# A change to a kernel

A Trainium2 kernel in Tile for eight cores. Each change is traced through the code before it is run; then its result is given, and at the end why.

## The inputs

From the reference program:

~~~python
D_MODEL = 1024
BATCH = 1
SEQ = 512
DEPTH = 1
PLE_DIM = 256
MOBA_HEADS = 8
MOBA_HEAD_DIM = D_MODEL // 16
MOBA_WIDTH = MOBA_HEADS * MOBA_HEAD_DIM
MOBA_BLOCK = 256
MOBA_TOPK = 3
MOBA_Q_CHUNK = 64
RET_HEADS = 4
RET_HEAD_DIM = D_MODEL // 8
RET_WIDTH = RET_HEADS * RET_HEAD_DIM
RET_CHUNK = 256
MIX_WIDTH = MOBA_WIDTH + RET_WIDTH
IN_PROJ_WIDTH = 3 * MOBA_WIDTH + 4 * RET_WIDTH
SEQ_PAD_MULTIPLE = 256
D_FF = 2816
CONV_WIDTH = 3
RMS_EPS = 1e-6
GN_EPS = 1e-5
kernel_name = "hymba_moba_retnet_convffn_ple"
_drawn_inputs = setup_float32
def setup_float32(seed: int = 0) -> dict:
    key = jax.random.key(0)
    ks = jax.random.split(key, 17)
    f32 = jnp.float32
    def nrm(k, shape, scale):
        return jax.random.normal(k, shape, f32) * scale
    def gain(k, shape):
        return 1.0 + 0.02 * jax.random.normal(k, shape, f32)
    return {
        "x": nrm(ks[0], (BATCH, SEQ, D_MODEL), 1.0),
        "p": nrm(ks[1], (DEPTH, BATCH, SEQ, PLE_DIM), 1.0),
        "attn_norm": gain(ks[2], (DEPTH, D_MODEL)),
        "w_in": nrm(ks[3], (DEPTH, D_MODEL, IN_PROJ_WIDTH), D_MODEL ** -0.5),
        "ret_norm": gain(ks[4], (DEPTH, RET_WIDTH)),
        "w_out": nrm(ks[5], (DEPTH, MIX_WIDTH, D_MODEL), MIX_WIDTH ** -0.5),
        "ffn_norm": gain(ks[6], (DEPTH, D_MODEL)),
        "w_up": nrm(ks[7], (DEPTH, D_MODEL, D_FF), D_MODEL ** -0.5),
        "w_gate": nrm(ks[8], (DEPTH, D_MODEL, D_FF), D_MODEL ** -0.5),
        "conv_w": nrm(ks[9], (DEPTH, CONV_WIDTH, D_FF), CONV_WIDTH ** -0.5),
        "conv_b": nrm(ks[10], (DEPTH, D_FF), 0.01),
        "w_down": nrm(ks[11], (DEPTH, D_FF, D_MODEL), D_FF ** -0.5),
        "ple_norm": gain(ks[12], (DEPTH, D_MODEL)),
        "w_ple": nrm(ks[13], (DEPTH, PLE_DIM, D_MODEL), PLE_DIM ** -0.5),
        "w_ple_gate": nrm(ks[14], (DEPTH, D_MODEL, D_MODEL), D_MODEL ** -0.5),
        "final_norm": gain(ks[15], (D_MODEL,)),
    }
def setup_float32(seed=0):
    import zlib
    import numpy as np
    out = dict(_drawn_inputs(seed))
    spreads = {}
    factors = {'attn_norm': 3.098,
     'ret_norm': 7.192,
     'ffn_norm': 10.718,
     'conv_b': 31.787,
     'ple_norm': 200.0,
     'final_norm': 23.374,
     'p': 6.569,
     'w_ple': 6.536,
     'w_ple_gate': 8.0}
    for name, (base, spread) in spreads.items():
        noise = np.random.default_rng([zlib.crc32(name.encode()), seed]).standard_normal(out[name].shape)
        drawn = base * np.exp(spread * noise) if base else spread * noise
        out[name] = __import__('jax').numpy.asarray(drawn.astype(out[name].dtype))
    for name, factor in factors.items():
        out[name] = (out[name] * factor).astype(out[name].dtype)
    return out
def setup_inputs():
    return {k: jnp.asarray(v).astype(jnp.bfloat16) for k, v in setup_float32(0).items()}
~~~

## The kernel

This version passes the check below.

~~~python
import math
import numpy as np
from concourse import mybir, bass
ALL = ("core_a", "core_b", "hbm")
F32, F16, BF = mybir.dt.float32, mybir.dt.float16, mybir.dt.bfloat16
I32 = mybir.dt.int32
ACT = mybir.ActivationFunctionType
ALU = mybir.AluOpType
AX = mybir.AxisListType
ENG = mybir.EngineType
S, D, NC = 512, 1024, 8
NH = 2
T = S // NH
RC = T // NC
NR = NH * RC
FF = 2816 // NC
MT = ((0, 128), (128, 128), (256, 96))
GROUP = [list(range(8))]
def input_shard_spec():
    return {
        "w_out": (None, None, ALL),
        "w_up": (None, None, ALL),
        "w_gate": (None, None, ALL),
        "w_down": (None, ALL, None),
        "conv_w": (None, None, ALL),
        "conv_b": (None, ALL),
    }
def kernel(tc, ins, outs):
    nc = tc.nc
    V, A, G, PE, SP = nc.vector, nc.scalar, nc.gpsimd, nc.tensor, nc.sync
    out = outs[0]
    x = ins["x"][0]
    w_in = ins["w_in"][0]
    head = np.zeros((8, 128, 2), np.float32)
    for c in range(8):
        head[c, :, 0] = 2.0 ** -(c + 1)
        head[c, :, 1] = math.log1p(-(2.0 ** (-5 - c // 2)))
    head_d = nc.inline_tensor(head, name="head_consts")
    stack = []
    def enter(cm):
        stack.append(cm)
        return cm.__enter__()
    sb = enter(tc.tile_pool(name="sb", bufs=1))
    wk = enter(tc.tile_pool(name="wk", bufs=2))
    pq = enter(tc.tile_pool(name="pq", bufs=8, space=bass.MemoryType.PSUM))
    def psum(shape, dt=F32):
        return pq.tile(shape, dt, name="p")
    pid = SP.partition_id()
    enter(tc.manual_schedule(engines={ENG.PE, ENG.Activation, ENG.DVE, ENG.SP}))
    xx2 = [sb.tile([128, 2, D], BF, name=f"x{i}", tag=f"big{i}") for i in range(2)]
    xt = [xx2[i // 2][:, i % 2, :] for i in range(4)]
    A.preload_act_table_set("natural_log_exp_and_others")
    va = sb.tile([8, 128], BF, name="va")
    A.dma_start(out=va[:], in_=ins["attn_norm"][0].rearrange("(k p) -> k p", p=128))
    for i in range(4):
        (SP, A)[i // 2].dma_start(out=xt[i], in_=x[128 * i:128 * i + 128, :])
    vec = sb.tile([16, 128], BF, name="vec")
    for j, src in enumerate((ins["ple_norm"][0], ins["final_norm"])):
        A.dma_start(out=vec[8 * j:8 * j + 8, :], in_=src.rearrange("(k p) -> k p", p=128))
    headc = sb.tile([128, 2], F32, name="headc")
    SP.dma_start(out=headc[:], in_=head_d[bass.ds(pid, 1), :, :].rearrange("a p c -> (a p) c"))
    def wcols(dst, off, n):
        return SP.dma_start(out=dst, in_=w_in[:, bass.ds(off, n)].rearrange("(k p) c -> p k c", p=128))
    pair = (pid // 2) * 128
    own = pid * 64
    oth = (pid // 2) * 256 + 64 - pid * 64
    wmqk = sb.tile([128, 8, 128], BF, name="wmqk")
    wrqk = sb.tile([128, 8, 256], BF, name="wrqk")
    wv = sb.tile([128, 8, 256], BF, name="wv")
    wcols(wmqk[:, :, 0:64], own, 64)
    wcols(wmqk[:, :, 64:128], own + 512, 64)
    wcols(wrqk[:, :, 0:128], pair + 1536, 128)
    wcols(wrqk[:, :, 128:256], pair + 2048, 128)
    wcols(wv[:, :, 0:64], own + 1024, 64)
    wcols(wv[:, :, 64:128], own + 2560, 64)
    wcols(wv[:, :, 128:192], oth + 2560, 64)
    wcols(wv[:, :, 192:256], own + 3072, 64)
    gret = sb.tile([128, 1], BF, name="gret")
    SP.dma_start(out=gret[64:128, :], in_=ins["ret_norm"][0, bass.ds(own, 64)].rearrange("(p o) -> p o", o=1))
    fno = sb.tile([128, 1], BF, name="fno")
    SP.dma_start(out=fno[:], in_=ins["ffn_norm"][0, bass.ds(pid * 128, 128)].rearrange("(p o) -> p o", o=1))
    wo = sb.tile([128, 8, 128], BF, name="wo")
    for p0 in (0, 64):
        SP.dma_start(out=wo[p0:p0 + 64], in_=ins["w_out"][0, 8 * p0:8 * p0 + 512, :].rearrange("(r p) n -> p r n", p=64))
    xr = sb.tile([128, 4, 128], BF, name="xr")
    SP.dma_start(out=xr[:], in_=x[:, bass.ds(pid * 128, 128)].rearrange("(i p) c -> p i c", p=128))
    cvr = sb.tile([4, FF], BF, name="cvr")
    SP.dma_start(out=cvr[0:3, :], in_=ins["conv_w"][0])
    SP.dma_start(out=cvr[3:4, :], in_=ins["conv_b"][:, :])
    wu = sb.tile([128, 8, FF], BF, name="wu")
    wg = sb.tile([128, 8, FF], BF, name="wg")
    for q in range(2):
        SP.dma_start(out=wu[:, 4 * q:4 * q + 4, :],
                     in_=ins["w_up"][0, 512 * q:512 * q + 512, :].rearrange("(k p) c -> p k c", p=128))
    def sp_after(anchor, **kw):
        d = SP.dma_start(**kw)
        tc.add_manual_dep(d.ins, anchor.ins.name,
                          mybir.DependencyInfo(mybir.DependencyClass.Sync, mybir.DependencyReason.DATA),
                          reason="load order")
    def load_wg(anchor):
        for q in range(2):
            sp_after(anchor, out=wg[:, 4 * q:4 * q + 4, :],
                     in_=ins["w_gate"][0, 512 * q:512 * q + 512, :].rearrange("(k p) c -> p k c", p=128))
    wd = sb.tile([128, 3, D], BF, name="wd")
    po = sb.tile([NR, 256], BF, name="po")
    wp = sb.tile([128, 2, D], BF, name="wp")
    wpg = sb.tile([128, 8, D], BF, name="wpg")
    def load_rest(anchor):
        sp_after(anchor, out=wd[:, 0:2, :], in_=ins["w_down"][0, 0:256, :].rearrange("(k p) n -> p k n", p=128))
        sp_after(anchor, out=wd[0:96, 2, :], in_=ins["w_down"][0, 256:352, :])
        for h in range(NH):
            sp_after(anchor, out=po[RC * h:RC * h + RC, :], in_=ins["p"][0, 0, bass.ds(pid * RC + T * h, RC), :])
        sp_after(anchor, out=wp[:], in_=ins["w_ple"][0].rearrange("(k p) n -> p k n", p=128))
        for q in range(4):
            sp_after(anchor, out=wpg[:, 2 * q:2 * q + 2, :],
                     in_=ins["w_ple_gate"][0, 256 * q:256 * q + 256, :].rearrange("(k p) n -> p k n", p=128))
    wrm = sb.tile([128, 512], BF, name="wrm")
    V.memset(wrm[:], 0.0)
    ones16 = sb.tile([128, 128], F16, name="ones16")
    V.memset(ones16[:], 1.0)
    id16 = sb.tile([128, 128], F16, name="id16")
    G.affine_select(id16[:], ones16[:], [[-1, 128]], ALU.is_equal, 0.0, base=0, channel_multiplier=1)
    idb = sb.tile([128, 128], BF, name="idb")
    V.tensor_copy(idb[:], id16[:])
    onesb = sb.tile([128, 128], BF, name="onesb")
    V.memset(onesb[:], 1.0)
    cst = sb.tile([128, 5], F32, name="cst")
    V.memset(cst[:, 0:1], 1e-6)
    V.memset(cst[:, 1:2], 1e-5)
    V.memset(cst[:, 2:3], -0.5 * math.log(128.0))
    V.memset(cst[:, 3:5], -0.5)
    eps6, eps5, lns = cst[:, 0:1], cst[:, 1:2], cst[:, 2:3]
    diff = sb.tile([128, 512], F32, name="diff", tag="big2")
    G.iota(diff[:], [[1, 512]], base=0, channel_multiplier=-1, allow_small_or_imprecise_dtypes=True)
    ones32 = sb.tile([128, 128], F32, name="ones32")
    V.memset(ones32[:], 1.0)
    id32 = sb.tile([128, 128], F32, name="id32")
    V.tensor_copy(id32[:], id16[:])
    def warm(n, cols=512):
        ps = psum([128, 512])
        for _ in range(n):
            PE.matmul(ps[:, 0:cols], wrm[:, 0:128], wrm[:, 0:cols], start=True, stop=True)
    gT = sb.tile([128, 32], F32, name="gT")
    def load_gains():
        gps = psum([128, 8], BF)
        PE.transpose(gps[:], va[:], idb[0:8, 0:8])
        V.tensor_copy(gT[:, 0:8], gps[:])
    def load_gains2():
        gps = psum([128, 16], BF)
        PE.transpose(gps[:], vec[:], idb[0:16, 0:16])
        V.tensor_copy(gT[:, 16:32], gps[:])
    def gbc(j, n=RC):
        return gT[:, 8 * j:8 * j + 8].unsqueeze(2).to_broadcast([128, 8, n])
    decay = sb.tile([128, 512], F32, name="decay")
    alibi = sb.tile([128, 512], F16, name="alibi")
    def tables_act():
        dect = sb.tile([128, 512], F32, name="dect", tag="big3")
        A.activation(dect[:], diff[:], ACT.Exp, scale=headc[:, 1:2], bias=lns)
        G.affine_select(decay[:], dect[:], [[1, 512]], ALU.is_ge, 0.0, base=0, channel_multiplier=-1)
    def tables_dve():
        alt = sb.tile([128, 512], F16, name="alt")
        V.tensor_scalar(alt[:], diff[:], -384.0, headc[:, 0:1], ALU.add, ALU.mult)
        G.affine_select(alibi[:], alt[:], [[-1, 512]], ALU.is_ge, -60000.0, base=384, channel_multiplier=1)
    cw = sb.tile([128, 3, 4], F32, name="cw")
    def conv_consts():
        cps = psum([128, 3, 4], BF)
        for m, (c0, cn) in enumerate(MT):
            PE.transpose(cps[0:cn, m, :], cvr[:, c0:c0 + cn], idb[0:4, 0:4])
        V.tensor_copy(cw[:, 0:2, :], cps[:, 0:2, :])
        V.tensor_copy(cw[0:96, 2, :], cps[0:96, 2, :])
    hT = sb.tile([128, 8, S], F16, name="hT")
    rs1 = sb.tile([128, 4], F32, name="rs1")
    ss1 = sb.tile([128, 4], F32, name="ss1")
    def norm_sq(i, eng):
        junk = wk.tile([128, D], BF, name="junk")
        if eng is A:
            A.activation(junk[:], xt[i], ACT.Square, scale=1.0 / 32, accum_out=ss1[:, i:i + 1])
        else:
            V.scalar_tensor_tensor(junk[:], xt[i], 1.0 / D, xt[i], ALU.mult, ALU.mult,
                                   accum_out=ss1[:, i:i + 1])
    def norm_rs(i):
        A.activation(rs1[:, i:i + 1], ss1[:, i:i + 1], ACT.Ln, bias=eps6)
        A.activation(rs1[:, i:i + 1], rs1[:, i:i + 1], ACT.Exp, scale=-0.5)
    nps = {}
    ndg = {}
    def norm_dg(i):
        dg = sb.tile([128, 128], F16, name=f"dg{i}")
        A.activation(dg[:], id16[:], ACT.Copy, scale=rs1[:, i:i + 1])
        ndg[i] = dg
    def norm_mm(i):
        dg = ndg[i]
        for kk in range(2):
            ps = psum([128, 4, 128])
            for k in range(4):
                kc = 4 * kk + k
                PE.matmul(ps[:, k, :], xt[i][:, 128 * kc:128 * kc + 128], dg[:], start=True, stop=True)
            nps[i, kk] = ps
    def norm_ev(i, kk, eng):
        ps = nps[i, kk]
        if eng is V:
            V.tensor_tensor(hT[:, 4 * kk:4 * kk + 4, 128 * i:128 * i + 128], ps[:],
                            gT[:, 4 * kk:4 * kk + 4].unsqueeze(2).to_broadcast([128, 4, 128]), ALU.mult)
        else:
            for k in range(4 * kk, 4 * kk + 4):
                A.activation(hT[:, k, 128 * i:128 * i + 128], ps[:, k - 4 * kk, :], ACT.Copy, scale=gT[:, k:k + 1])
    xrT = sb.tile([128, S], F32, name="xrT")
    peT = sb.tile([128, 8, NR], F32, name="peT")
    fnf = sb.tile([128, 1], F32, name="fnf")
    def own_cols():
        ps = psum([128, 4, 128], BF)
        for i in range(4):
            PE.transpose(ps[:, i, :], xr[:, i, :], idb[:])
        A.activation(xrT[:], ps[:].rearrange("p i c -> p (i c)"), ACT.Copy)
        V.tensor_copy(fnf[:], fno[:])
    def ple_part():
        ps = psum([128, 2, NR], BF)
        for k in range(2):
            PE.transpose(ps[:, k, :], po[:, 128 * k:128 * k + 128], idb[0:NR, 0:NR])
        pT = sb.tile([128, 2, NR], BF, name="pT")
        V.tensor_copy(pT[:], ps[:])
        ps2 = psum([128, 8, NR])
        for m in range(8):
            for k in range(2):
                PE.matmul(ps2[:, m, :], wp[:, k, 128 * m:128 * m + 128], pT[:, k, :], start=(k == 0), stop=(k == 1))
        A.activation(peT[:], ps2[:], ACT.Copy, scale=0.5)
    qT = sb.tile([64, S], F16, name="qT")
    kT = sb.tile([64, S], F16, name="kT")
    rqT = sb.tile([128, S], F16, name="rqT")
    rkT = sb.tile([128, S], F16, name="rkT")
    vvh = [sb.tile([128, 2, 192], F16, name=f"vv{h}") for h in range(NH)]
    vv = [vvh[i // 2][:, i % 2, :] for i in range(4)]
    def hs(h):
        return slice(T * h, T * h + T)
    pqk, pr_, = {}, {}
    def qk_mm(h):
        ps = psum([128, T])
        for k in range(8):
            PE.matmul(ps[:], wmqk[:, k, :], hT[:, k, hs(h)], start=(k == 0), stop=(k == 7))
        pqk[h] = ps
    def qk_ev(h):
        A.activation(qT[:, hs(h)], pqk[h][0:64, :], ACT.Copy, scale=0.125)
        V.tensor_copy(kT[:, hs(h)], pqk[h][64:128, :])
    def r_mm(h, j):
        ps = psum([128, T])
        for k in range(8):
            PE.matmul(ps[:], wrqk[:, k, 128 * j:128 * j + 128], hT[:, k, hs(h)], start=(k == 0), stop=(k == 7))
        pr_[h, j] = ps
    def r_ev(h, j, eng):
        dst = (rqT, rkT)[j]
        if eng is A:
            A.activation(dst[:, hs(h)], pr_[h, j][:], ACT.Copy)
        else:
            V.tensor_copy(dst[:, hs(h)], pr_[h, j][:])
    pvs, sgs = {}, {}
    def v_mm(h):
        ps = psum([128, 2, 256])
        for ii in range(2):
            i = 2 * h + ii
            for k in range(8):
                PE.matmul(ps[:, ii, :], hT[:, k, 128 * i:128 * i + 128], wv[:, k, :], start=(k == 0), stop=(k == 7))
        pvs[h] = ps
    def v_ev(h):
        A.activation(vvh[h][:], pvs[h][:, :, 0:192], ACT.Copy)
    def g_act(h):
        e = sb.tile([128, 2, 64], F32, name=f"sge{h}")
        sgs[h] = e
        A.activation(e[:], pvs[h][:, :, 192:256], ACT.Exp, scale=-1.0)
        A.activation(e[:], e[:], ACT.Ln, bias=1.0)
        A.activation(e[:], e[:], ACT.Exp, scale=-1.0)
    def g_ev(h):
        V.tensor_tensor(sgs[h][:], sgs[h][:], pvs[h][:, :, 192:256], ALU.mult)
    mixT = [sb.tile([128, 8, RC], F16, name=f"mixT{h}") for h in range(NH)]
    def mixcols(h, p0, ii, n=128):
        return mixT[h][p0:p0 + 64].rearrange("p s r -> p (s r)")[:, 128 * ii:128 * ii + n]
    prs, dgl, ptp = {}, {}, {}
    scs, lls = {}, {}
    def sc_mm(i):
        n = 128 * (i + 1)
        sc = psum([128, 512])
        PE.matmul(sc[:, 0:n], id16[:], alibi[:, 384 - 128 * i:512], start=True, stop=False)
        PE.matmul(sc[:, 0:n], qT[:, 128 * i:128 * i + 128], kT[:, 0:n], start=False, stop=True)
        scs[i] = sc
    def sc_exp(i):
        n = 128 * (i + 1)
        sc = scs[i]
        nm = sb.tile([128, 1], F32, name=f"nm{i}")
        V.tensor_reduce(nm[:], sc[:, 0:n], AX.X, ALU.max, negate=True)
        pr = sb.tile([128, n], F16, name=f"pr{i}")
        l = sb.tile([128, 1], F32, name=f"l{i}")
        A.activation(pr[:], sc[:, 0:n], ACT.Exp, bias=nm[:], accum_out=l[:])
        prs[i], lls[i] = pr, l
    def sc_dg(i):
        rl = sb.tile([128, 1], F32, name=f"rl{i}")
        V.reciprocal(rl[:], lls[i][:])
        dg = sb.tile([128, 128], F16, name=f"dgl{i}")
        A.activation(dg[:], id16[:], ACT.Copy, scale=rl[:])
        dgl[i] = dg
    def moba_t(i, eng):
        n = 128 * (i + 1)
        pt = psum([128, 512])
        for j in range(i + 1):
            PE.matmul(pt[:, 128 * j:128 * j + 128], prs[i][:, 128 * j:128 * j + 128], dgl[i][:], start=True, stop=True)
        pts = sb.tile([128, n], F16, name=f"pts{i}")
        if eng is A:
            A.activation(pts[:], pt[:, 0:n], ACT.Copy)
        else:
            V.tensor_copy(pts[:], pt[:, 0:n])
        ptp[i] = pts
    mos = {}
    def mo_mm(h):
        o = psum([64, T])
        for ii in range(2):
            i = 2 * h + ii
            for j in range(i + 1):
                PE.matmul(o[:, 128 * ii:128 * ii + 128], vv[j][:, 0:64], ptp[i][:, 128 * j:128 * j + 128],
                          start=(j == 0), stop=(j == i))
        mos[h] = o
    def mo_ev(h):
        A.activation(mixcols(h, 0, 0, T), mos[h][:], ACT.Copy)
    stt = {}
    def ret_s(h):
        for j in range(2 * (h + 1)):
            q0 = max(T * h, 128 * j)
            w = T * h + T - q0
            ps = psum([128, T])
            PE.matmul(ps[:, 0:w], rkT[:, 128 * j:128 * j + 128], rqT[:, q0:q0 + w], start=True, stop=True)
            st = sb.tile([128, w], F16, name=f"st{h}{j}")
            stt[h, j] = (st, q0)
            V.tensor_tensor(st[:], ps[:, 0:w], decay[:, q0 - 128 * j:q0 - 128 * j + w], ALU.mult)
    ons = {}
    ops = {}
    def ret_o(h):
        o = psum([128, 2, 128])
        for ii in range(2):
            i = 2 * h + ii
            for j in range(i + 1):
                st, q0 = stt[h, j]
                c = 128 * i - q0
                PE.matmul(o[:, ii, :], st[:, c:c + 128], vv[j][:, 64:192], start=(j == 0), stop=(j == i))
        ops[h] = o
    def ret_gn(h):
        o = ops[h]
        ba = wk.tile([128, 2, 2], F32, name="ba")
        bs = wk.tile([128, 2, 6], F32, name="bs")
        for ii in range(2):
            V.bn_stats(bs[:, ii, :], o[:, ii, :])
        for ii in range(2):
            V.bn_aggr(ba[:, ii, :], bs[:, ii, :])
        rs = wk.tile([128, 2], F32, name="grs")
        A.activation(rs[:], ba[:, :, 1], ACT.Ln, bias=eps5)
        A.activation(rs[:], rs[:], ACT.Exp, scale=-0.5)
        on = sb.tile([128, 2, 64], F32, name=f"on{h}")
        for ii in range(2):
            V.tensor_scalar(on[:, ii, :], o[:, ii, 0:64], ba[:, ii, 0:1], rs[:, ii:ii + 1], ALU.subtract, ALU.mult)
        og = sb.tile([128, 2, 64], F16, name=f"og{h}")
        V.tensor_tensor(og[:], on[:], sgs[h][:], ALU.mult)
        ons[h] = og
    def ret_t(h):
        tp = psum([128, T], F16)
        for ii in range(2):
            PE.transpose(tp[64:128, 128 * ii:128 * ii + 128], ons[h][:, ii, :], id16[:])
        return V.tensor_scalar(mixcols(h, 64, 0, T), tp[64:128, :], gretf[64:128, :], None, ALU.mult)
    def rsqrt_dve(ps, eps, mul=1.0):
        xx = wk.tile([128, RC], F32, name="nx")
        V.tensor_scalar(xx[:], ps, 1.0 / D, eps, ALU.mult, ALU.add)
        sh = wk.tile([128, RC], I32, name="nsh")
        V.tensor_scalar(sh[:], xx[:].bitcast(I32), 1, None, ALU.logical_shift_right)
        y = wk.tile([128, RC], F32, name="ny")
        V.tensor_scalar(y[:].bitcast(I32), sh[:], -1.0, float(0x5F3759DF), ALU.mult, ALU.add)
        a = wk.tile([128, RC], F32, name="na")
        for _ in range(2):
            V.tensor_tensor(a[:], y[:], y[:], ALU.mult)
            V.scalar_tensor_tensor(a[:], a[:], -0.5, xx[:], ALU.mult, ALU.mult)
            V.scalar_tensor_tensor(y[:], a[:], 1.5, y[:], ALU.add, ALU.mult)
        return y
    def bc(t):
        return t[:].unsqueeze(1).to_broadcast([128, 8, RC])
    def sumsq(src):
        sq = wk.tile([128, 8, RC], BF, name="sq")
        A.activation(sq[:], src, ACT.Square)
        ps = psum([128, RC])
        for m in range(8):
            PE.matmul(ps[:], onesb[:], sq[:, m, :], start=(m == 0), stop=(m == 7))
        return ps
    def gather(dst, src, stream, **kw):
        with tc.collective(replica_groups=GROUP, shared_outs=[dst], sems=1, stream=stream) as cc:
            inc = cc.remote_dma_broadcast_einops(dst, src, remote_sem=cc.sems[0], **kw)
            cc.wait_inc(cc.sems[0], inc, acquire=[dst])
    hA, mixR = {}, {}
    x2o, rdg, part, rsb = {}, {}, {}, {}
    ssA = {}
    def attn_send(h):
        mixR[h] = sb.tile([128, 8, T], F16, name=f"mixR{h}")
        gather(mixR[h][:], mixT[h][:].rearrange("p s r -> p (s r)"), f"m{h}", repeat="R P F -> S P R F")
    pao, sqs = {}, {}
    def ao_mm(h):
        ps = psum([128, T])
        for r in range(8):
            PE.matmul(ps[:], wo[:, r, :], mixR[h][:, r, :], start=(r == 0), stop=(r == 7))
        pao[h] = ps
    def attn_out(h):
        x2 = sb.tile([128, T], F32, name=f"x2o{h}")
        x2o[h] = x2
        V.tensor_tensor(x2[:], pao[h][:], xrT[:, hs(h)], ALU.add)
        sq = wk.tile([128, T], BF, name="sqo")
        A.activation(sq[:], x2[:], ACT.Square)
        h2 = sb.tile([128, T], F16, name=f"h2{h}")
        V.tensor_scalar(h2[:], x2[:], fnf[:], None, ALU.mult)
        hA[h] = sb.tile([128, 8, T], F16, name=f"hA{h}")
        gather(hA[h][:], h2[:], f"g{h}", repeat="R P F -> S P R F")
        sqs[h] = sq
    def ao_ss(h):
        sq, x2 = sqs[h], x2o[h]
        ss = psum([128, 2])
        for t in range(2):
            PE.matmul(ss[:, t:t + 1], sq[:, 128 * t:128 * t + 128], onesb[:, 0:1], start=True, stop=True)
        so = sb.tile([128, 2], F32, name=f"so{h}")
        V.tensor_copy(so[:], ss[:])
        ssA[h] = sb.tile([128, 8, 2], F32, name=f"ssA{h}")
        gather(ssA[h][:], so[:], f"s{h}", repeat="R P F -> S P R F")
        part[h] = sb.tile([128, 8, 9, RC], BF, name=f"part{h}", tag=f"big{h}")
        A.activation(part[h][:, :, 8, :].bitcast(F16), x2[:].rearrange("p (s r) -> p s r", s=8), ACT.Copy)
    def rows_dg(h):
        s2 = sb.tile([128, 2], F32, name=f"s2{h}")
        V.tensor_reduce(s2[:], ssA[h][:].rearrange("p r t -> p t r"), AX.X, ALU.add)
        G.tensor_scalar(s2[:], s2[:], 1.0 / D, 1e-6, ALU.mult, ALU.add)
        r2 = sb.tile([128, 2], F32, name=f"r2{h}")
        G.tensor_tensor(r2[:], s2[:], cst[:, 3:5], ALU.pow)
        dg = sb.tile([128, 2, 128], F32, name=f"dgr{h}")
        for t in range(2):
            V.tensor_scalar(dg[:, t, :], id32[:], r2[:, t:t + 1], None, ALU.mult)
        rdg[h] = dg
    def rows_bc(h):
        ps = psum([128, T])
        PE.matmul(ps[:], ones32[:], rdg[h][:].rearrange("p t c -> p (t c)"), start=True, stop=True)
        rsb[h] = sb.tile([128, T], F32, name=f"rsb{h}")
        A.activation(rsb[h][:], ps[:], ACT.Copy)
    act, fps = {}, {}
    up = [sb.tile([128, S + 2], F32, name=f"u{m}") for m in range(3)]
    for m in range(3):
        G.memset(up[m][:, 0:2], 0.0)
    def ffn_mm(h, m):
        c0, cn = MT[m]
        ps = psum([128, 2, T])
        fps[h, m] = ps
        for j, w in enumerate((wu, wg)):
            for k in range(8):
                mm = PE.matmul(ps[0:cn, j, :], w[:, k, c0:c0 + cn], hA[h][:, k, :], start=(k == 0), stop=(k == 7))
        return mm
    fg, fc = {}, {}
    def act_a(h, m):
        c0, cn = MT[m]
        ps, u, t = fps[h, m], up[m], T * h
        V.tensor_tensor(u[0:cn, t + 2:t + T + 2], ps[0:cn, 0, :], rsb[h][0:cn], ALU.mult)
        c = wk.tile([128, T], F32, name="cv")
        A.activation(c[0:cn], u[0:cn, t + 2:t + T + 2], ACT.Identity, scale=cw[0:cn, m, 2:3], bias=cw[0:cn, m, 3:4])
        gs = wk.tile([128, T], F16, name="gs")
        V.tensor_tensor(gs[0:cn], ps[0:cn, 1, :], rsb[h][0:cn], ALU.mult)
        fg[h, m], fc[h, m] = gs, c
    def act_b(h, m):
        c0, cn = MT[m]
        c, u, t = fc[h, m], up[m], T * h
        V.scalar_tensor_tensor(c[0:cn], u[0:cn, t + 1:t + T + 1], cw[0:cn, m, 1:2], c[0:cn], ALU.mult, ALU.add)
        V.scalar_tensor_tensor(c[0:cn], u[0:cn, t:t + T], cw[0:cn, m, 0:1], c[0:cn], ALU.mult, ALU.add)
        ge = wk.tile([128, T], F16, name="ge")
        A.activation(ge[0:cn], c[0:cn], ACT.Gelu_apprx_tanh)
        fc[h, m] = ge
    def act_c(h, m):
        c0, cn = MT[m]
        a = sb.tile([128, T], BF, name=f"act{h}{m}")
        act[h, m] = a
        V.tensor_tensor(a[0:cn], fc[h, m][0:cn], fg[h, m][0:cn], ALU.mult)
    def down(h, mp):
        ps = psum([128, 2, T])
        for j in range(2):
            m = 2 * mp + j
            for k, (c0, cn) in enumerate(MT):
                PE.matmul(ps[:, j, :], wd[0:cn, k, 128 * m:128 * m + 128], act[h, k][0:cn], start=(k == 0), stop=(k == 2))
        for j in range(2):
            m = 2 * mp + j
            dst = part[h][:, :, m, :]
            src = ps[:, j, :].rearrange("p (s r) -> p s r", s=8)
            if m % 8 in (1, 3, 5, 7):
                V.tensor_copy(dst, src)
            else:
                A.activation(dst, src, ACT.Copy)
    ts = {}
    def tail_send(h):
        rcv = sb.tile([128, 8, 9 * RC], BF, name=f"rcv{h}")
        ts["rcv", h] = rcv
        gather(rcv[:], part[h][:].rearrange("p s m r -> p s (m r)"), f"r{h}", rearrange="R P S F -> S P R F")
    def tail_acc(h):
        rcv = ts["rcv", h]
        ps = psum([128, 8 * RC])
        for r in range(8):
            PE.matmul(ps[:], idb[:], rcv[:, r, 0:8 * RC], start=(r == 0), stop=(r == 7))
        x3 = sb.tile([128, 8, RC], F32, name=f"x3{h}")
        V.tensor_tensor(x3[:], ps[:].rearrange("p (m r) -> p m r", m=8),
                        rcv[:, :, 8 * RC:].bitcast(F16), ALU.add)
        x3h = sb.tile([128, 8, RC], F16, name=f"x3h{h}")
        V.scalar_tensor_tensor(x3h[:], x3[:], 1.0 / 16, gbc(2), ALU.mult, ALU.mult)
        ts["x3", h], ts["x3h", h] = x3, x3h
    def tail_z(h):
        x3, x3h = ts["x3", h], ts["x3h", h]
        ss = sumsq(x3[:])
        z = [psum([128, 4, RC]) for _ in range(2)]
        for m in range(8):
            for k in range(8):
                PE.matmul(z[m // 4][:, m % 4, :], wpg[:, k, 128 * m:128 * m + 128], x3h[:, k, :],
                          start=(k == 0), stop=(k == 7))
        rs = rsqrt_dve(ss[:], 1e-6)
        x4 = sb.tile([128, 8, RC], F32, name=f"x4{h}")
        rb = rs[:].unsqueeze(1).to_broadcast([128, 4, RC])
        for a in range(2):
            v = x4[:, 4 * a:4 * a + 4, :]
            V.tensor_tensor(v, z[a][:], rb, ALU.mult)
            A.activation(v, v, ACT.Tanh, scale=8.0)
        for a in range(2):
            v = x4[:, 4 * a:4 * a + 4, :]
            V.scalar_tensor_tensor(v, v, 1.0, peT[:, 4 * a:4 * a + 4, RC * h:RC * h + RC], ALU.add, ALU.mult)
        sq = sb.tile([128, 8, RC], BF, name=f"sqy{h}")
        for a in range(2):
            v = x4[:, 4 * a:4 * a + 4, :]
            V.tensor_tensor(v, v, x3[:, 4 * a:4 * a + 4, :], ALU.add)
            A.activation(sq[:, 4 * a:4 * a + 4, :], v, ACT.Square)
        ts["x4", h], ts["sq", h] = x4, sq
    def tail_y(h):
        x4 = ts["x4", h]
        sq = ts["sq", h]
        ss = psum([RC, 1])
        for m in range(8):
            PE.matmul(ss[:], sq[:, m, :], onesb[:, 0:1], start=(m == 0), stop=(m == 7))
        xg = wk.tile([128, 8, RC], BF, name="xgy")
        V.tensor_tensor(xg[:], x4[:], gbc(3), ALU.mult)
        tp = psum([RC, 8, 128], BF)
        for m in range(8):
            PE.transpose(tp[:, m, :], xg[:, m, :], idb[:])
        rs = rsqrt_rows(ss[:], h)
        y = sb.tile([RC, D], BF, name=f"y{h}", tag=f"big{2 + h}")
        V.tensor_scalar(y[:, 0:512], tp[:, 0:4, :].rearrange("p m c -> p (m c)"), rs[:], None, ALU.mult)
        A.activation(y[:, 512:1024], tp[:, 4:8, :].rearrange("p m c -> p (m c)"), ACT.Copy, scale=rs[:])
        yall = sb.tile([RC, 8, D], BF, name=f"yall{h}")
        gather(yall[:], y[:], f"y{h}", repeat="R P F -> S P R F")
        SP.dma_start(out=out[0, T * h:T * h + T, :].rearrange("(s r) n -> r s n", s=8), in_=yall[:])
    def rsqrt_rows(ps, h):
        t = wk.tile([RC, 4], F32, name="nr")
        if h == 1:
            V.tensor_scalar(t[:, 0:1], ps, 1.0 / D, 1e-6, ALU.mult, ALU.add)
            r = wk.tile([RC, 1], F32, name="nrr")
            G.tensor_tensor(r[:], t[:, 0:1], cst[0:RC, 3:4], ALU.pow)
            return r
        xx, y, a = t[:, 0:1], t[:, 1:2], t[:, 2:3]
        sh = wk.tile([RC, 1], I32, name="nrs")
        V.tensor_scalar(xx, ps, 1.0 / D, 1e-6, ALU.mult, ALU.add)
        V.tensor_scalar(sh[:], xx.bitcast(I32), 1, None, ALU.logical_shift_right)
        V.tensor_scalar(y.bitcast(I32), sh[:], -1.0, float(0x5F3759DF), ALU.mult, ALU.add)
        for _ in range(2):
            V.tensor_tensor(a, y, y, ALU.mult)
            V.scalar_tensor_tensor(a, a, -0.5, xx, ALU.mult, ALU.mult)
            V.scalar_tensor_tensor(y, a, 1.5, y, ALU.add, ALU.mult)
        r = wk.tile([RC, 1], F32, name="nrr")
        V.tensor_copy(r[:], y)
        return r
    warm(10)
    norm_sq(0, A)
    norm_sq(1, V)
    norm_rs(0)
    norm_dg(0)
    load_gains()
    norm_rs(1)
    norm_dg(1)
    norm_mm(0)
    warm(1)
    norm_ev(0, 0, V)
    norm_ev(0, 1, V)
    norm_sq(2, A)
    norm_sq(3, V)
    norm_rs(2)
    norm_dg(2)
    norm_mm(1)
    warm(3)
    norm_rs(3)
    norm_dg(3)
    norm_ev(1, 0, V)
    norm_ev(1, 1, V)
    norm_mm(2)
    tables_dve()
    qk_mm(0)
    norm_ev(2, 0, V)
    norm_ev(2, 1, A)
    qk_ev(0)
    norm_mm(3)
    sc_mm(0)
    sc_mm(1)
    norm_ev(3, 0, V)
    norm_ev(3, 1, A)
    qk_mm(1)
    sc_exp(0)
    sc_exp(1)
    qk_ev(1)
    tables_act()
    r_mm(0, 0)
    r_mm(0, 1)
    sc_mm(2)
    sc_mm(3)
    sc_dg(0)
    sc_dg(1)
    r_ev(0, 0, A)
    r_ev(0, 1, V)
    sc_exp(2)
    sc_exp(3)
    ret_s(0)
    moba_t(0, V)
    moba_t(1, V)
    v_mm(0)
    gretf = sb.tile([128, 1], F32, name="gretf")
    V.tensor_copy(gretf[64:128, :], gret[64:128, :])
    v_ev(0)
    g_act(0)
    g_ev(0)
    ret_o(0)
    mo_mm(0)
    r_mm(1, 0)
    r_mm(1, 1)
    ret_gn(0)
    mo_ev(0)
    mixed = ret_t(0)
    attn_send(0)
    load_wg(mixed)
    sc_dg(2)
    sc_dg(3)
    r_ev(1, 0, A)
    r_ev(1, 1, V)
    own_cols()
    v_mm(1)
    ret_s(1)
    moba_t(2, A)
    moba_t(3, A)
    ao_mm(0)
    v_ev(1)
    attn_out(0)
    g_act(1)
    ret_o(1)
    mo_mm(1)
    conv_consts()
    load_gains2()
    g_ev(1)
    ao_ss(0)
    ret_gn(1)
    mo_ev(1)
    warm(3)
    ret_t(1)
    attn_send(1)
    warm(3)
    rows_dg(0)
    ffn_mm(0, 0)
    rows_bc(0)
    ao_mm(1)
    attn_out(1)
    A.preload_act_table_set("gelu_apprx_tanh_and_others")
    ffn_mm(0, 1)
    act_a(0, 0)
    act_b(0, 0)
    ao_ss(1)
    ffn_mm(0, 2)
    act_a(0, 1)
    act_c(0, 0)
    act_b(0, 1)
    rows_dg(1)
    load_rest(ffn_mm(1, 0))
    rows_bc(1)
    act_a(0, 2)
    act_c(0, 1)
    act_b(0, 2)
    ffn_mm(1, 1)
    act_a(1, 0)
    act_c(0, 2)
    act_b(1, 0)
    down(0, 0)
    down(0, 1)
    down(0, 2)
    act_a(1, 1)
    act_c(1, 0)
    down(0, 3)
    tail_send(0)
    ffn_mm(1, 2)
    act_b(1, 1)
    act_a(1, 2)
    act_c(1, 1)
    act_b(1, 2)
    ple_part()
    act_c(1, 2)
    tail_acc(0)
    for mp in range(4):
        down(1, mp)
    tail_send(1)
    tail_z(0)
    tail_y(0)
    warm(3)
    tail_acc(1)
    tail_z(1)
    tail_y(1)
    for cm in reversed(stack):
        cm.__exit__(None, None, None)
~~~

## The check

Each version is built for the chip and then run in the instruction-level simulator with its race detector on. The run must end, and the outputs must be finite and agree with the reference within bounds. A version can fail by a data race, a semaphore race, a deadlock, NaN or inf, wrong values, a read of memory that it has not written, or a refusal by the build. The simulator fills memory that was never written with NaN and refuses most reads of bytes that still belong to an earlier tile. Tile gives a tile its slot at its first write; tiles of one tag take their slots in the order in which the code first writes them, while other ready work may be reordered; a deadlock over slots is found when the kernel is built. The race detector takes semaphore waits and drains, with what follows from them, as order. Queue order serves between TensorE's matmuls and transposes, except in the row-tile case below; on another engine it does not order a compute instruction's write after an earlier compute instruction's read, whatever the distance. It also counts as data races, when nothing orders them, two engines on one PSUM bank and 32-partition quadrant, reads included; two matmuls from different row tiles of one tiling mode into one bank and quadrant; and two Pool instructions in which different Q7 cores both read or both write the same 16 partitions, the cores being counted from each operand's start partition. A wait on an engine's compute instruction covers its earlier compute instructions. Most reads of SBUF or PSUM bytes last written under another tensor's name are refused, padding included.

## Change 1, to the kernel above

~~~diff
--- before.py
+++ after.py
@@ -97,17 +97,17 @@
         tc.add_manual_dep(d.ins, anchor.ins.name,
                           mybir.DependencyInfo(mybir.DependencyClass.Sync, mybir.DependencyReason.DATA),
                           reason="load order")
-    def load_wg(anchor):
-        for q in range(2):
-            sp_after(anchor, out=wg[:, 4 * q:4 * q + 4, :],
+    for q in range(2):
+        SP.dma_start(out=wg[:, 4 * q:4 * q + 4, :],
                      in_=ins["w_gate"][0, 512 * q:512 * q + 512, :].rearrange("(k p) c -> p k c", p=128))
     wd = sb.tile([128, 3, D], BF, name="wd")
     po = sb.tile([NR, 256], BF, name="po")
     wp = sb.tile([128, 2, D], BF, name="wp")
     wpg = sb.tile([128, 8, D], BF, name="wpg")
-    def load_rest(anchor):
+    def load_wd(anchor):
         sp_after(anchor, out=wd[:, 0:2, :], in_=ins["w_down"][0, 0:256, :].rearrange("(k p) n -> p k n", p=128))
         sp_after(anchor, out=wd[0:96, 2, :], in_=ins["w_down"][0, 256:352, :])
+    def load_rest(anchor):
         for h in range(NH):
             sp_after(anchor, out=po[RC * h:RC * h + RC, :], in_=ins["p"][0, 0, bass.ds(pid * RC + T * h, RC), :])
         sp_after(anchor, out=wp[:], in_=ins["w_ple"][0].rearrange("(k p) n -> p k n", p=128))
@@ -422,10 +422,14 @@
         A.activation(part[h][:, :, 8, :].bitcast(F16), x2[:].rearrange("p (s r) -> p s r", s=8), ACT.Copy)
     def rows_dg(h):
         s2 = sb.tile([128, 2], F32, name=f"s2{h}")
+        rdg["s2", h] = s2
         V.tensor_reduce(s2[:], ssA[h][:].rearrange("p r t -> p t r"), AX.X, ALU.add)
         G.tensor_scalar(s2[:], s2[:], 1.0 / D, 1e-6, ALU.mult, ALU.add)
         r2 = sb.tile([128, 2], F32, name=f"r2{h}")
         G.tensor_tensor(r2[:], s2[:], cst[:, 3:5], ALU.pow)
+        rdg["r2", h] = r2
+    def rows_dg2(h):
+        r2 = rdg["r2", h]
         dg = sb.tile([128, 2, 128], F32, name=f"dgr{h}")
         for t in range(2):
             V.tensor_scalar(dg[:, t, :], id32[:], r2[:, t:t + 1], None, ALU.mult)
@@ -452,9 +456,9 @@
         c0, cn = MT[m]
         ps, u, t = fps[h, m], up[m], T * h
         V.tensor_tensor(u[0:cn, t + 2:t + T + 2], ps[0:cn, 0, :], rsb[h][0:cn], ALU.mult)
-        c = wk.tile([128, T], F32, name="cv")
+        c = sb.tile([128, T], F32, name=f"cv{h}{m}", tag=f"cv{m}")
         A.activation(c[0:cn], u[0:cn, t + 2:t + T + 2], ACT.Identity, scale=cw[0:cn, m, 2:3], bias=cw[0:cn, m, 3:4])
-        gs = wk.tile([128, T], F16, name="gs")
+        gs = sb.tile([128, T], F16, name=f"gs{h}{m}", tag=f"gs{m}")
         V.tensor_tensor(gs[0:cn], ps[0:cn, 1, :], rsb[h][0:cn], ALU.mult)
         fg[h, m], fc[h, m] = gs, c
     def act_b(h, m):
@@ -462,7 +466,7 @@
         c, u, t = fc[h, m], up[m], T * h
         V.scalar_tensor_tensor(c[0:cn], u[0:cn, t + 1:t + T + 1], cw[0:cn, m, 1:2], c[0:cn], ALU.mult, ALU.add)
         V.scalar_tensor_tensor(c[0:cn], u[0:cn, t:t + T], cw[0:cn, m, 0:1], c[0:cn], ALU.mult, ALU.add)
-        ge = wk.tile([128, T], F16, name="ge")
+        ge = sb.tile([128, T], F16, name=f"ge{h}{m}", tag=f"ge{m}")
         A.activation(ge[0:cn], c[0:cn], ACT.Gelu_apprx_tanh)
         fc[h, m] = ge
     def act_c(h, m):
@@ -480,7 +484,7 @@
             m = 2 * mp + j
             dst = part[h][:, :, m, :]
             src = ps[:, j, :].rearrange("p (s r) -> p s r", s=8)
-            if m % 8 in (1, 3, 5, 7):
+            if m in (1, 4, 7):
                 V.tensor_copy(dst, src)
             else:
                 A.activation(dst, src, ACT.Copy)
@@ -494,21 +498,27 @@
         ps = psum([128, 8 * RC])
         for r in range(8):
             PE.matmul(ps[:], idb[:], rcv[:, r, 0:8 * RC], start=(r == 0), stop=(r == 7))
+        ts["acc", h] = ps
+    def tail_x3(h):
+        rcv = ts["rcv", h]
         x3 = sb.tile([128, 8, RC], F32, name=f"x3{h}")
-        V.tensor_tensor(x3[:], ps[:].rearrange("p (m r) -> p m r", m=8),
+        V.tensor_tensor(x3[:], ts["acc", h][:].rearrange("p (m r) -> p m r", m=8),
                         rcv[:, :, 8 * RC:].bitcast(F16), ALU.add)
         x3h = sb.tile([128, 8, RC], F16, name=f"x3h{h}")
         V.scalar_tensor_tensor(x3h[:], x3[:], 1.0 / 16, gbc(2), ALU.mult, ALU.mult)
         ts["x3", h], ts["x3h", h] = x3, x3h
-    def tail_z(h):
+    def tail_zmm(h):
         x3, x3h = ts["x3", h], ts["x3h", h]
-        ss = sumsq(x3[:])
+        ts["ssz", h] = sumsq(x3[:])
         z = [psum([128, 4, RC]) for _ in range(2)]
         for m in range(8):
             for k in range(8):
                 PE.matmul(z[m // 4][:, m % 4, :], wpg[:, k, 128 * m:128 * m + 128], x3h[:, k, :],
                           start=(k == 0), stop=(k == 7))
-        rs = rsqrt_dve(ss[:], 1e-6)
+        ts["z", h] = z
+    def tail_z(h):
+        x3, z = ts["x3", h], ts["z", h]
+        rs = rsqrt_dve(ts["ssz", h][:], 1e-6)
         x4 = sb.tile([128, 8, RC], F32, name=f"x4{h}")
         rb = rs[:].unsqueeze(1).to_broadcast([128, 4, RC])
         for a in range(2):
@@ -574,123 +584,126 @@
     norm_ev(0, 0, V)
     norm_ev(0, 1, V)
     norm_sq(2, A)
-    norm_sq(3, V)
     norm_rs(2)
     norm_dg(2)
     norm_mm(1)
-    warm(3)
+    warm(2)
+    norm_ev(1, 0, V)
+    norm_ev(1, 1, V)
+    norm_sq(3, A)
+    tables_dve()
+    qk_mm(0)
+    qk_ev(0)
     norm_rs(3)
     norm_dg(3)
-    norm_ev(1, 0, V)
-    norm_ev(1, 1, V)
     norm_mm(2)
-    tables_dve()
-    qk_mm(0)
-    norm_ev(2, 0, V)
-    norm_ev(2, 1, A)
-    qk_ev(0)
-    norm_mm(3)
     sc_mm(0)
     sc_mm(1)
-    norm_ev(3, 0, V)
-    norm_ev(3, 1, A)
-    qk_mm(1)
+    norm_ev(2, 0, V)
     sc_exp(0)
     sc_exp(1)
-    qk_ev(1)
     tables_act()
     r_mm(0, 0)
     r_mm(0, 1)
-    sc_mm(2)
-    sc_mm(3)
     sc_dg(0)
     sc_dg(1)
+    norm_ev(2, 1, V)
     r_ev(0, 0, A)
     r_ev(0, 1, V)
-    sc_exp(2)
-    sc_exp(3)
+    norm_mm(3)
+    moba_t(0, V)
     ret_s(0)
-    moba_t(0, V)
     moba_t(1, V)
     v_mm(0)
+    norm_ev(3, 0, V)
+    norm_ev(3, 1, A)
     gretf = sb.tile([128, 1], F32, name="gretf")
     V.tensor_copy(gretf[64:128, :], gret[64:128, :])
     v_ev(0)
     g_act(0)
-    g_ev(0)
     ret_o(0)
     mo_mm(0)
-    r_mm(1, 0)
-    r_mm(1, 1)
+    qk_mm(1)
+    g_ev(0)
     ret_gn(0)
     mo_ev(0)
     mixed = ret_t(0)
     attn_send(0)
-    load_wg(mixed)
+    load_wd(mixed)
+    qk_ev(1)
+    r_mm(1, 0)
+    sc_mm(2)
+    sc_mm(3)
+    sc_exp(2)
+    sc_exp(3)
+    r_mm(1, 1)
+    r_ev(1, 0, A)
+    r_ev(1, 1, V)
     sc_dg(2)
     sc_dg(3)
-    r_ev(1, 0, A)
-    r_ev(1, 1, V)
     own_cols()
     v_mm(1)
     ret_s(1)
-    moba_t(2, A)
-    moba_t(3, A)
     ao_mm(0)
     v_ev(1)
     attn_out(0)
+    ao_ss(0)
+    moba_t(2, A)
+    moba_t(3, A)
     g_act(1)
     ret_o(1)
     mo_mm(1)
     conv_consts()
     load_gains2()
     g_ev(1)
-    ao_ss(0)
     ret_gn(1)
     mo_ev(1)
-    warm(3)
+    A.preload_act_table_set("gelu_apprx_tanh_and_others")
+    rows_dg(0)
+    warm(4)
     ret_t(1)
     attn_send(1)
-    warm(3)
-    rows_dg(0)
+    rows_dg2(0)
     ffn_mm(0, 0)
     rows_bc(0)
+    ffn_mm(0, 1)
+    act_a(0, 0)
+    act_a(0, 1)
+    act_b(0, 0)
     ao_mm(1)
     attn_out(1)
-    A.preload_act_table_set("gelu_apprx_tanh_and_others")
-    ffn_mm(0, 1)
-    act_a(0, 0)
-    act_b(0, 0)
+    ffn_mm(0, 2)
     ao_ss(1)
-    ffn_mm(0, 2)
-    act_a(0, 1)
+    act_a(0, 2)
+    act_b(0, 1)
     act_c(0, 0)
-    act_b(0, 1)
+    act_b(0, 2)
+    act_c(0, 1)
     rows_dg(1)
+    act_c(0, 2)
+    rows_dg2(1)
     load_rest(ffn_mm(1, 0))
     rows_bc(1)
-    act_a(0, 2)
-    act_c(0, 1)
-    act_b(0, 2)
-    ffn_mm(1, 1)
     act_a(1, 0)
-    act_c(0, 2)
-    act_b(1, 0)
     down(0, 0)
     down(0, 1)
     down(0, 2)
-    act_a(1, 1)
-    act_c(1, 0)
     down(0, 3)
     tail_send(0)
+    ffn_mm(1, 1)
+    act_a(1, 1)
+    act_b(1, 0)
     ffn_mm(1, 2)
+    ple_part()
+    act_a(1, 2)
     act_b(1, 1)
-    act_a(1, 2)
+    act_c(1, 0)
     act_c(1, 1)
+    tail_acc(0)
     act_b(1, 2)
-    ple_part()
+    tail_x3(0)
+    tail_zmm(0)
     act_c(1, 2)
-    tail_acc(0)
     for mp in range(4):
         down(1, mp)
     tail_send(1)
@@ -698,6 +711,8 @@
     tail_y(0)
     warm(3)
     tail_acc(1)
+    tail_x3(1)
+    tail_zmm(1)
     tail_z(1)
     tail_y(1)
     for cm in reversed(stack):
~~~

### Trace

1. Hunks in order.
 - `load_wg` becomes two plain `SP.dma_start` calls into `wg`. `load_rest` is split, and its `wd` loads move to `load_wd`.
 - `rows_dg` is split. `r2` passes through `rdg["r2", h]` to `rows_dg2`, and `rdg["s2", h]` is only stored.
 - `cv`, `gs`, `ge` move from `wk` (two slots each) to `sb`, with tags `cv{m}`, `gs{m}`, `ge{m}` and one slot each.
 - `down` gives `m in (1, 4, 7)` to VectorE.
 - `tail_acc` is split into `tail_acc` and `tail_x3`, and `tail_z` into `tail_zmm` and `tail_z`. PSUM tiles cross between them in `ts`.
 - The call list is reordered: row block 3 is delayed, `norm_sq(3)` is on ScalarE, the gelu preload comes earlier, and the tail of half 0 is interleaved with `down(1, mp)`.

2. Loads. Does anything read `wg`, `wd`, `po`, `wp` or `wpg` before it is written? `wg` is loaded at the start into its own tag and first read in `ffn_mm(0, 0)`. `load_wd(mixed)` takes as anchor the VectorE instruction returned by `ret_t(0)`, which precedes it and needs nothing from these loads. `down(0, 0)` comes much later. `load_rest(ffn_mm(1, 0))` keeps its anchor and precedes `ple_part()` and `tail_zmm(0)`. Every byte has its writer first.

3. `norm_sq(3, A)`: `ACT.Square` with `scale=1.0 / 32` sums x²/1024, the same as `1.0 / D`. It writes `ss1[:, 3:4]` before `norm_rs(3)`, and `norm_dg(3)` precedes `norm_mm(3)`.

4. Are reads of `hT` early? `qk_mm(0)` reads tokens 0..255, which `norm_ev(0, *)` and `norm_ev(1, *)` write before it. `r_mm(0, *)` and `v_mm(0)` use the same tokens. `qk_mm(1)` reads 256..511: `norm_ev(2, 0)`, `(2, 1)`, `(3, 0)` and `(3, 1)` all stand above it. `sc_mm(2)` and `sc_mm(3)` follow `qk_ev(1)`. `moba_t(0)` follows `sc_dg(0)`, and `ret_s(0)` follows `tables_act` and both `r_ev(0, *)`. `mo_mm(1)` follows `moba_t(2)`, `moba_t(3)` and `v_ev(1)`. No early read remains.

5. Single-slot tags. For m=0, `cv0` is last read by the two VectorE lines and the gelu of `act_b(0, 0)`, and `gs0` and `ge0` by `act_c(0, 0)`. `act_a(1, 0)` stands after `act_c(0, 2)`. For m=1, `act_c(0, 1)` precedes `act_a(1, 1)` and `act_b(1, 1)`. For m=2, `act_c(0, 2)` precedes `act_a(1, 2)` and `act_b(1, 2)`. No second owner waits on a reader that stands behind it, and no in-order engine cycle forms.

6. Conv rows. `act_a(1, 0)` writes `u[258:514]`, while `act_b(0, 0)` has read up to column 257 and as low as 0. `act_b(1, 0)` reads columns 256 and 257 from `act_a(0, 0)`. Values are as before.

7. PSUM slots, first part. `norm_mm(2)` opens two tiles and `sc_mm(0)`, `sc_mm(1)` two more: four live. `norm_ev(2, 0)` and the two `sc_exp` leave one; `r_mm(0, *)` makes three. `norm_ev(2, 1)` and `r_ev` empty the pool. Later `norm_mm(3)` holds two while `moba_t(0)`, two `ret_s(0)` tiles, `moba_t(1)` and `v_mm(0)` pass: at most seven even if none of these is freed.

8. The long holder is `pvs[1]`, live from `v_mm(1)` to `g_ev(1)`. After it come four `ret_s(1)` tiles, `ao_mm(0)`, `ao_ss(0)`, `moba_t(2)` and `moba_t(3)`: the eighth later tile is `moba_t(3)`. Would that tile have to take the slot of `pvs[1]`? Under strict rotation it would: its copy on ScalarE precedes `g_act(1)`, which `g_ev(1)` needs, and that closes a cycle. Slots here come from a free pool, however, with a release depending on a tile's accessors. The `ret_s(1)` tiles are read by `V.tensor_tensor` ahead of that point, `pao[0]` by `attn_out(0)`, and `ss` by `V.tensor_copy`. Free slots therefore exist, and at most a few tiles are live. The rotation reading is not what the allocator does.

9. PSUM slots, tail. `tail_zmm(0)` leaves `ss` and two `z` tiles live, three in all. Four `down(1, mp)` tiles fit in the other five slots, and their readers precede `tail_z(0)`. -style count aside, `z` is [128, 4, 32] fp32, 512 bytes, and each column group of eight matmuls closes before the next starts, as the Trainium skill's PSUM page requires for groups sharing a bank and quadrant when each begins with `start=True`.

10. `down` copies. For mp=0, m=0 is read by ScalarE and m=1 by VectorE from one bank. The PSUM page calls two engines on one bank and quadrant a collision, reads included; Tile's bank tracking puts a wait between such accesses within a tensor. All of `part[h][:, :, 0..7, :]` is written before `tail_send`, and index 8 in `ao_ss`. `part[0]` takes `big0` after `norm_mm(1)`, and `part[1]` takes `big1` after `norm_mm(3)`, so the `x` tiles are finished.

11. Gelu preload. After it ScalarE runs Copy, Square, Identity, gelu and Tanh. Do any Ln or Exp remain? `ret_gn(1)` and `g_act(1)` stand above it, and `rows_dg` uses `ALU.pow` on GpSimd, SBUF only. Square in `attn_out(1)` is newly behind the preload, but the ScalarE page says a pass puts in whatever load an activation needs. Values hold.

12. Collectives. Trigger order stays m0, g0, s0, m1, g1, s1, r0, r1, y0, y1. `rows_dg(0)` now waits for s0 ahead of `attn_send(1)`; s0 depends on every core's `ao_ss(0)`, which is earlier everywhere. `tail_acc(0)` on TensorE waits for r0 before `down(1, *)`; r0 depends only on `down(0, *)`. No cross-core loop. Each stream has its own name and fresh destination.

13. Split values. `tail_x3(0)` reads `ts["acc", 0]`, set by `tail_acc(0)` just before; `tail_zmm` sets `ts["ssz"]` and `ts["z"]` before `tail_z`; half 1 repeats this. `gbc(2)` was filled by `load_gains2`. `peT` is ready from `ple_part()` before `tail_z(0)`.

14. Space. `wk` loses 2×(1024+512+512)=4096 bytes and `sb` gains 3×2048=6144: growth 2 KiB. A rough sum of tiles gives about 195 KiB against the 208 KiB usable, so it fits.

15. Weighing: no certain fault was met. The riskiest new access is the `moba_t(3)` PSUM write while `pvs[1]` is held, closed by the free-pool allocation and the earlier `V.tensor_tensor(st[:], ps[:, 0:w], ...)` releases. A slot deadlock is the residual risk. The forecast is a pass.

Verdict before the run: it passes the check (chance of passing: 80 in 100).

### Result

The version passed the check.

## Why change 1 passed

A near version deadlocked:

~~~text
concourse.bass_interp.DeadlockException: Deadlock detected!
Tile gs_751 (needed by I-752, InstTensorTensor from kernel.py::462) is waiting for a slot of tag 'gs' (without tag= or offset=, a tile's tag is its name) of pool 'wk' (bufs=2); all of that tag's slots are held by gs_685, gs_690.
If the tiles on a line above must be live at the same time, raise bufs= for their tag or give some of them another tag.
Core 0, ins I-753, InstTensorScalarPtr from kernel.py::467 deadlocked waiting for instruction I-752, InstTensorTensor from kernel.py::462 to start in instruction I-753
[cut]
~~~

From that version to this one:

~~~diff
--- before.py
+++ after.py
@@ -457,7 +457,7 @@
         ps, u, t = fps[h, m], up[m], T * h
         V.tensor_tensor(u[0:cn, t + 2:t + T + 2], ps[0:cn, 0, :], rsb[h][0:cn], ALU.mult)
-        c = wk.tile([128, T], F32, name="cv")
+        c = sb.tile([128, T], F32, name=f"cv{h}{m}", tag=f"cv{m}")
         A.activation(c[0:cn], u[0:cn, t + 2:t + T + 2], ACT.Identity, scale=cw[0:cn, m, 2:3], bias=cw[0:cn, m, 3:4])
-        gs = wk.tile([128, T], F16, name="gs")
+        gs = sb.tile([128, T], F16, name=f"gs{h}{m}", tag=f"gs{m}")
         V.tensor_tensor(gs[0:cn], ps[0:cn, 1, :], rsb[h][0:cn], ALU.mult)
         fg[h, m], fc[h, m] = gs, c
@@ -467,5 +467,5 @@
         V.scalar_tensor_tensor(c[0:cn], u[0:cn, t + 1:t + T + 1], cw[0:cn, m, 1:2], c[0:cn], ALU.mult, ALU.add)
         V.scalar_tensor_tensor(c[0:cn], u[0:cn, t:t + T], cw[0:cn, m, 0:1], c[0:cn], ALU.mult, ALU.add)
-        ge = wk.tile([128, T], F16, name="ge")
+        ge = sb.tile([128, T], F16, name=f"ge{h}{m}", tag=f"ge{m}")
         A.activation(ge[0:cn], c[0:cn], ACT.Gelu_apprx_tanh)
         fc[h, m] = ge
@@ -659,4 +659,5 @@
     ret_gn(1)
     mo_ev(1)
+    A.preload_act_table_set("gelu_apprx_tanh_and_others")
     rows_dg(0)
     warm(4)
@@ -672,5 +673,4 @@
     ao_mm(1)
     attn_out(1)
-    A.preload_act_table_set("gelu_apprx_tanh_and_others")
     ffn_mm(0, 2)
     ao_ss(1)
~~~

The change breaks most easily at the FFN gate tiles. The new order runs `act_a(0, 0)`, `act_a(0, 1)` and `act_a(0, 2)` before `act_c(0, 0)`, and each `gs` is last read in its `act_c`. Three `gs` tiles must therefore live at once. The line that holds is `gs = sb.tile([128, T], F16, name=f"gs{h}{m}", tag=f"gs{m}")`: one slot per m, and each half-0 `act_c` precedes the `act_a` of half 1 that reuses its tag.

The near version kept `gs = wk.tile([128, T], F16, name="gs")`. Its message says tag 'gs' of pool 'wk' (bufs=2) is held by gs_685 and gs_690 while gs_751 waits, and that I-753, from `act_b`, waits for I-752. By the call list these are the tiles of `act_a(0, 0)`, `act_a(0, 1)` and `act_a(0, 2)`: the third `gs` in written order is the first that two slots cannot hold, and the `act_b(0, 1)` that follows it begins with the line of I-753. VectorE runs in written order there, so the freeing `act_c(0, 0)` stands behind the write that needs the slot. The rule comes from the message and the manual schedule in the code.

`cv` and `ge` would have fitted two slots in half 0. The kernel before the change was protected by `act_c(0, 0)` standing before `act_a(0, 2)`. Tile finds this while building, so no program would reach a chip.

The trace in hindsight. The forecast was right. Step 5 decided it: it placed each tag's last reader before its next owner. It did not count how many `gs` tiles live together under two slots, which is three.

Step 6 is false in "has read up to column 257": `act_b(0, 0)` reads `u[0:cn, t + 1:t + T + 1]`, columns 1 to 256, and `t:t + T`, 0 to 255. Column 257 is read by the Identity activation in `act_a(0, 0)`. The conclusion is unaffected. Step 12 is also too narrow in "r0 depends only on `down(0, *)`": `tail_send(0)` sends index 8 of `part[0]` too, which `ao_ss(0)` writes; that call stands earlier on every core, so no loop follows.

Step 15 named the `moba_t(3)` PSUM write as riskiest; the near version's run points to `gs`. The pass settles the slot-deadlock doubt of steps 8 and 15 for this build.

To carry over. When calls that fill and drain a rotating tile are reordered under a manual schedule, count the tiles filled before the first drain against the tag's slots, and check that the drain precedes the fill that reuses a slot.
